# A change to a kernel

A Trainium2 kernel in raw Bass. Each change is traced through the code before it is run; then its result is given, and at the end why.

## The inputs

From the reference program:

~~~python
D_MODEL = 1024
BATCH = 1
SEQ = 256
DEPTH = 2
PLE_DIM = 256
D_MIX = D_MODEL
CONV_WIDTH = D_MIX // 4
CONV_GROUPS = 4
CONV_KERNEL = 31
SSD_WIDTH = D_MIX // 2
SSD_HEADDIM = 64
SSD_HEADS = SSD_WIDTH // SSD_HEADDIM
SSD_NGROUPS = 2
SSD_STATE = 128
SSD_CONV = 4
SSD_CHUNK = 128
MLA_HEADS = 4
MLA_NOPE_DIM = 64
MLA_ROPE_DIM = 32
MLA_V_DIM = D_MIX // 4 // MLA_HEADS
MLA_WIDTH = MLA_HEADS * MLA_V_DIM
MLA_Q_RANK = D_MODEL // 4
MLA_KV_RANK = D_MODEL // 8
ROPE_BASE = 10000.0
Q_BLOCK = 128
D_FF = 7 * D_MODEL // 2
N_EXPERTS = 8
TOP_K = 2
MOE_BLOCK = 128
N_DENSE = (DEPTH + 1) // 2
N_MOE = DEPTH // 2
CONV_IN = 2 * CONV_WIDTH
SSD_XBC = SSD_WIDTH + 2 * SSD_NGROUPS * SSD_STATE
IN_COLS = CONV_IN + SSD_WIDTH + SSD_XBC + SSD_HEADS + MLA_Q_RANK + MLA_KV_RANK + MLA_ROPE_DIM
RMS_EPS = 1e-6
LN_EPS = 1e-5
kernel_name = 'hybrid_conv_ssd_mla_moe_ple_trunk'
~~~

The reference program's inputs, by name, type and shape:

~~~text
x: float32 [1, 256, 1024]
p: float32 [2, 1, 256, 256]
positions: int32 [1, 256]
attn_norm_g: float32 [2, 1024]
w_in: float32 [2, 1024, 2472]
conv_dw_w: float32 [2, 31, 256]
conv_dw_b: float32 [2, 256]
conv_ln_g: float32 [2, 256]
conv_ln_b: float32 [2, 256]
ssd_conv_w: float32 [2, 4, 1024]
ssd_conv_b: float32 [2, 1024]
ssd_dt_bias: float32 [2, 8]
ssd_a_log: float32 [2, 8]
ssd_d: float32 [2, 8]
ssd_norm_g: float32 [2, 512]
mla_q_norm_g: float32 [2, 256]
mla_w_uq: float32 [2, 256, 384]
mla_kv_norm_g: float32 [2, 128]
mla_w_ukv: float32 [2, 128, 512]
w_out: float32 [2, 1024, 1024]
ffn_norm_g: float32 [2, 1024]
dense_w_gate: float32 [1, 1024, 3584]
dense_w_up: float32 [1, 1024, 3584]
dense_w_down: float32 [1, 3584, 1024]
moe_router: float32 [1, 1024, 8]
moe_w_gate: float32 [1, 8, 1024, 3584]
moe_w_up: float32 [1, 8, 1024, 3584]
moe_w_down: float32 [1, 8, 3584, 1024]
ple_norm_g: float32 [2, 1024]
ple_w_gate: float32 [2, 1024, 1024]
ple_w_proj: float32 [2, 256, 1024]
final_norm_g: float32 [1024]
~~~

## The kernel

This version passes the check below. Parts that the changes do not touch are left out, as marked.

~~~python
from contextlib import ExitStack
import numpy as np
import concourse.bass as bass
from concourse import mybir
F32 = mybir.dt.float32
F32R = mybir.dt.float32r
I32 = mybir.dt.int32
U32 = mybir.dt.uint32
ALU = mybir.AluOpType
ACT = mybir.ActivationFunctionType
AX = mybir.AxisListType
P = 128
D = 1024
KT = D // P
SEQ = 256
NT = SEQ // P
DEPTH = 2
# ... lines 18 to 61 left out
PAIRS = NE // 2
# ... lines 63 to 77 left out
def trunk(nc, params, x, p, positions, w_in, w_uq, w_ukv, w_out, dense_g, dense_u, dense_d, router,
          moe_g, moe_u, moe_d, ple_g, ple_p, final_g, out):
    with ExitStack() as ctx:
# ... lines 81 to 96 left out
        par = sb("par", CONST_N + DEPTH * LAYER_N)
# ... lines 98 to 107 left out
        psum = ctx.enter_context(nc.psum_tensor("psum", [P, 8, 512], F32))
# ... lines 109 to 114 left out
        def lp(L, name, i=0, n=1):
# ... lines 116 to 196 left out
        pT_hi = arena_a_r[:, 0:2 * SEQ].rearrange("p (k s) -> p k s", k=2)
        pT_lo = arena_a_r[:, 2 * SEQ:4 * SEQ].rearrange("p (k s) -> p k s", k=2)
# ... lines 199 to 238 left out
        x_hi_ready, y_hi_ready, conv_hi_ready, h_hi_ready, p_hi_ready, rt_ready = (sem(n) for n in (
            "x_hi_ready", "y_hi_ready", "conv_hi_ready", "h_hi_ready", "p_hi_ready", "rt_ready"))
# ... lines 241 to 263 left out
        class Banks:
# ... lines 265 to 269 left out
            def fill(self, pe, name, b):
                if self.count[b]:
                    pe.wait_ge(self.free[b], self.count[b])
                self.count[b] += 1
                self.uses[name] = (b, self.count[b])
                return psum[:, b, :]
            def is_full(self, name):
                return self.full[self.uses[name][0]]
            def filled(self, eng, name):
                b, n = self.uses[name]
                eng.wait_ge(self.full[b], n)
                return psum[:, b, :]
            def is_free(self, name):
                return self.free[self.uses[name][0]]
            def taken(self, name):
                b, n = self.uses[name]
                return self.free[b], n
        banks = Banks()
# ... lines 288 to 290 left out
        hT_full, hT_free, d_full, ysb_ready, sc_full, sc_free, xg_full, xg_free, consts_ready = (sem(n) for n in (
            "hT_full", "hT_free", "d_full", "ysb_ready", "sc_full", "sc_free", "xg_full", "xg_free",
# ... lines 293 to 301 left out
        def sc_done(i, n):
            return i * 4 + n + 1
        def xg_done(i, k, half=0):
# ... lines 305 to 363 left out
        def _(pe):
# ... lines 365 to 389 left out
            xTp, pTp = (xT_hi, xT_lo), (pT_hi, pT_lo)
            def transpose_x(key, added=None, bank0=0):
                for b in range(4):
                    o = banks.fill(pe, (key, b), bank0 + b)
                    for q in range(2):
                        for t in range(NT):
                            kt = 2 * b + q
                            c = q * SEQ + t * P
                            if added and kt % 4 == 0:
                                pe.wait_ge(*added(t, kt // 4))
                            by = ident if added else diag[:, t, :]
                            last = mm(o[:, c:c + P], h[:, t, kt * P:kt * P + P], by, start=True, stop=True)
                    last.then_inc(banks.is_full((key, b)), 1)
                    xT_banks[b] = banks.taken((key, b))
# ... lines 404 to 411 left out
            def channels_by_tokens(key, b):
                exact = EXACT[len(last_reader)]
                w = unit()
                o = banks.fill(pe, key, b)
# ... lines 416 to 428 left out
            def half_product(keys, bs, n, i):
                exact = EXACT[len(last_reader)]
                w = unit()
                for t in range(NT):
                    o = banks.fill(pe, keys[t], bs[t]) if i == 0 else psum[:, bs[t], :]
# ... lines 434 to 451 left out
            def mixers(L):
# ... lines 453 to 459 left out
                o = banks.fill(pe, ("cqT", L), 4)
# ... lines 461 to 465 left out
                o = banks.fill(pe, ("ckvT", L), 5)
# ... lines 467 to 473 left out
                for t in range(NT):
                    key = ("q", L, t)
                    o = banks.fill(pe, key, 2 + t)
# ... lines 477 to 479 left out
                for t in range(NT):
                    o = banks.fill(pe, ("kv", L, t), 4 + t)
# ... lines 482 to 489 left out
                for n, (buf, name) in enumerate(((qf, "qT"), (kf, "kT"))):
                    for t in range(NT):
                        o = banks.fill(pe, (name, L, t), 2 * n + t)
# ... lines 493 to 496 left out
                o = banks.fill(pe, ("acs", L), 4)
# ... lines 498 to 501 left out
                for t in range(NT):
                    o = banks.fill(pe, ("xtok", L, t), (5, 0)[t])
# ... lines 504 to 509 left out
                o = banks.fill(pe, ("cb", L), 1)
# ... lines 511 to 516 left out
                o = banks.fill(pe, ("btok", L), 4)
# ... lines 518 to 523 left out
                o = banks.fill(pe, ("sc", L, 0), 2)
# ... lines 525 to 527 left out
                for j in range(2):
                    key = ("sc", L, 1 + j)
                    o = banks.fill(pe, key, (3, 0)[j])
# ... lines 531 to 535 left out
                for t in range(NT):
                    for g in range(SG):
                        key = ("seg", L, t, g)
                        o = banks.fill(pe, key, (5, 4, 1, 2)[2 * t + g])
# ... lines 540 to 546 left out
                o = banks.fill(pe, ("prT", L, 0), 3)
# ... lines 548 to 551 left out
                for j in range(2):
                    key = ("prT", L, 1 + j)
                    o = banks.fill(pe, key, (0, 5)[j])
# ... lines 555 to 561 left out
                o = banks.fill(pe, ("st", L), 4)
# ... lines 563 to 566 left out
                for t in range(NT):
                    pe.wait_ge(*banks.taken(("xtok", L, t)))
                    key = ("yd", L, t)
                    o = banks.fill(pe, key, 1 + t)
# ... lines 571 to 577 left out
                o = banks.fill(pe, ("yo", L), 6)
# ... lines 579 to 583 left out
                o = banks.fill(pe, ("mean", L), 5)
# ... lines 585 to 588 left out
                o = banks.fill(pe, ("pv", L), 7)
# ... lines 590 to 595 left out
                def y_transposed(j, b):
                    key = ("yT", L, j)
                    o = banks.fill(pe, key, b)
# ... lines 599 to 606 left out
                o = banks.fill(pe, ("var", L), 5)
# ... lines 608 to 614 left out
                for i, pair in enumerate(OUT_ORDER):
# ... lines 616 to 622 left out
                    for n, key in enumerate(keys):
                        t, half = divmod(n, 2)
                        if i == 0:
                            acc[key] = banks.fill(pe, key, (7, 4, 5, 6)[n])
# ... lines 627 to 635 left out
            def hidden_T(cb):
                for t in range(NT):
                    key = ("hT", cb, t)
                    pe.wait_ge(*banks.taken(("u", cb, t)))
                    o = banks.fill(pe, key, 4 + t)
# ... lines 641 to 643 left out
            def dense():
                for cb in range(NCB):
                    tokens_by_channels([("g", cb, t) for t in range(NT)], (0, 1), FB)
                    if cb:
                        hidden_T(cb - 1)
                    tokens_by_channels([("u", cb, t) for t in range(NT)], (2, 3), FB)
                keys = [(t, half) for t in range(NT) for half in range(2)]
                acc = {key: banks.fill(pe, ("d", *key), b) for key, b in zip(keys, (6, 7, 0, 1))}
                for j in range(DOWN_UNITS):
                    w = unit()
                    if j == 1:
                        hidden_T(NCB - 1)
                    for t in range(NT):
                        pe.wait_ge(*banks.taken(("hT", j // 2, t)))
                    for t, half in keys:
                        for q in range(2):
                            kt = 2 * j + q
                            last = product(acc[t, half], at((hT_hi, hT_lo), ALLP, kt, slice(t * P, t * P + P)),
                                           at(w, ALLP, q, slice(half * 512, half * 512 + 512)),
                                           kt == 0, kt == FKT - 1)
                        if j == DOWN_UNITS - 1:
                            last.then_inc(banks.is_full(("d", t, half)), 1)
# ... lines 666 to 674 stand in the diff
                last.then_inc(banks.is_full(("pT", L)), 1)
                if L:
# ... lines 677 to 682 stand in the diff
                    for t in range(NT):
                        key = ("pp", L, half, t)
                        o = banks.fill(pe, key, (0 if L else 4) + 2 * half + t)
                        for k in range(2):
# ... lines 687 to 701 stand in the diff
            for L in range(DEPTH):
                pe.wait_ge(xs_ready, 2 * (L + 1))
                transpose_x(("n", 3 * L))
                mixers(L)
                if L == DEPTH - 1:
                    pe.wait_ge(gain_diag, KT)
                    for half in range(2):
                        o = banks.fill(pe, ("gain", half), 7 - half)
                        mm(o, ones, heavy_y[:, half * 512:half * 512 + 512], start=True, stop=True).then_inc(
                            banks.is_full(("gain", half)), 1)
                transpose_x(("n", 3 * L + 1), lambda t, half: banks.taken(("o", L, t, half)))
                if L == 0:
                    dense()
                    ple(0)
            pe.wait_ge(rt_ready, 1)
            o = banks.fill(pe, ("lgT",), 4)
            for kt in range(KT):
                wait_xT(kt)
                last = product(o[0:NE, 0:SEQ], at((rt_hi, rt_lo), ALLP, kt), at(xTp, ALLP, kt), kt == 0, kt == KT - 1)
            last.then_inc(banks.is_full(("lgT",)), 1)
            pe.wait_ge(*banks.taken(("lgT",)))
            o = banks.fill(pe, ("lg",), 5)
# ... lines 724 to 727 left out
            o = banks.fill(pe, ("rank",), 4)
# ... lines 729 to 780 left out
            def down_unit(i, k, j):
                w = moe_unit(i, k, DOWN0 + j, 2)
                if j == 0 and k:
                    pe.wait_ge(sc_free, sc_done(i, 3))
# ... lines 785 to 816 left out
            def light_gT(i, ch, q0):
                if q0 == 0:
# ... lines 819 to 821 left out
                    else:
                        pe.wait_ge(sc_free, sc_done(i, 0))
# ... lines 824 to 826 left out
            def light_uT(i, ch, q0):
                if q0 == 0:
# ... lines 829 to 831 left out
                    else:
                        pe.wait_ge(sc_free, sc_done(i, 1))
# ... lines 834 to 890 left out
                    down_unit(i, 1, j)
                    if j == 1:
                        light_uT(i, NCH - 1, 0)
                        pe.wait_ge(sel_ready, step_done(i + 1, 0))
                    if j == 6:
                        pe.wait_ge(hx_ready, i * NCH + NCH)
                    if 1 < j < 2 + KT:
                        gather(i + 1, 0, j - 2)
            pe.wait_ge(sel_ready, 1)
            for kt in range(KT):
                gather(0, 0, kt)
            pe.wait_ge(consts_ready, 1)
            pe.wait_ge(flag_ready, 1)
            n_iter = pe.value_load(order[0:1, 0:1], min_val=PAIRS, max_val=2 * PAIRS)
            for i in range(PAIRS - 1):
                heavy(i)
                light(i)
            with pe.Fori(PAIRS - 1, n_iter) as i:
                heavy(i)
                light(i)
            def after_unit(c, k):
# ... lines 912 to 918 stand in the diff
                    w = after_unit(1 + 2 * half + i, HALF_K)
                    for t in range(NT):
                        o = banks.fill(pe, keys[t], bs[t]) if i == 0 else psum[:, bs[t], :]
                        for q in range(HALF_K):
                            kt = HALF_K * i + q
                            wait_xT(kt)
                            last = product(o, at(xTp, ALLP, kt, slice(t * P, t * P + P)), at(w, ALLP, q),
                                           kt == 0, kt == KT - 1)
                        if i:
                            last.then_inc(banks.is_full(keys[t]), 1)
                    if i == 0:
                        last.then_inc(unit_used, 1)
            used_before_moe.append(used[0])
        def moe_reader(i, k, c):
            if c == EXPERT_UNITS - 1:
                return d_full, d_done(i, k, 1)
            if c in GROUP_ENDS:
                n = GROUP_ENDS.index(c)
                return (g_full, u_full)[n % 2], ch_done(i, k, n // 2)
            before = c - sum(1 for n in GROUP_ENDS if n < c)
            return unit_used, i * (2 * MOE_USED) + k * MOE_USED + used_before_moe[0] + before + 1
        def after_reader(c, n_iter):
# ... lines 941 to 944 left out
            return unit_used, n_iter * (2 * MOE_USED) + used_before_moe[0] + 1
        @block.sync
        def _(sp):
# ... lines 948 to 957 left out
            n_iter = sp.value_load(order[0:1, 0:1], min_val=PAIRS, max_val=2 * PAIRS)
# ... lines 959 to 974 left out
            with sp.Fori(PAIRS - 1, n_iter) as i:
                experts(i)
            for c, u in enumerate(after_moe):
                sp.wait_ge(lo_ready, unit_of(n_iter, 0, c) - SLOTS + 1)
# ... lines 979 to 986 left out
        def _(pool):
            pool.dma_start(pos_i[:, :], positions).then_inc(pos_in, 16)
            for L in range(DEPTH):
# ... lines 990 to 996 left out
                if L == DEPTH - 1:
# ... lines 998 to 1003 left out
            pool.wait_ge(*banks.taken(("pT", DEPTH - 1)))
            pool.dma_start(gfin, final_g.rearrange("(a n) -> a n", a=1).to_broadcast([P, D])).then_inc(gfin_in, 16)
        @block.scalar
        def _(act):
# ... lines 1008 to 1016 left out
            def warm_up():
                warmings[0] += 1
                A(warm, const("ones", 1), ACT.Sqrt).then_inc(table_in, 1)
            def warmed():
                act.wait_ge(table_in, warmings[0])
            def square(k, i, quarters):
                t, half, there = quarters[i]
                act.wait_ge(*there)
                if i == 3:
                    act.wait_ge(sumsq, 4 * k + 1)
                A(squares[i % 3], h[:, t, half * 512:half * 512 + 512], ACT.Square,
                  accum_out=ss[:, 2 * t + half:2 * t + half + 1]).then_inc(sumsq, 1)
            def norm(k, quarters, squared=0):
                if k:
                    warm_up()
                for i in range(squared, 4):
                    square(k, i, quarters)
# ... lines 1034 to 1057 left out
            def mixers(L):
                f = L * (N0 - NF)
                o = banks.filled(act, ("conv", L, 1))
                A(csq.rearrange("p m s -> p (m s)"), o, ACT.Sigmoid).then_inc(banks.is_free(("conv", L, 1)), 1)
# ... lines 1062 to 1066 left out
                warm_up()
# ... lines 1068 to 1077 left out
                def take_xbc(j):
# ... lines 1079 to 1083 left out
                    A(xpad[:, 2 * j:2 * j + 2, SCONV - 1:], o.rearrange("p (m s) -> p m s", m=2), ACT.Copy).then_inc(
                        banks.is_free(("xbc", L, j)), 1)
# ... lines 1086 to 1093 left out
                last.then_inc(banks.is_free(("cqT", L)), 1)
                o = banks.filled(act, ("ckvT", L))
                A(ckvT, o[:, 0:SEQ], ACT.Copy, scale=lp(L, "kvg")).then_inc(banks.is_free(("ckvT", L)), 1)
# ... lines 1097 to 1105 left out
                for t in range(NT):
                    o = banks.filled(act, ("q", L, t))
                    A(qf[:, t, :, :], o[:, 0:MH * QD].rearrange("p (h d) -> p h d", h=MH), ACT.Copy).then_inc(
                        banks.is_free(("q", L, t)), 1)
                for t in range(NT):
                    o = banks.filled(act, ("kv", L, t)).rearrange("p (h d) -> p h d", h=MH)
                    A(kf[:, t, :, 0:NOPE], o[:, :, 0:NOPE], ACT.Copy)
                    A(vs[:, t, :, :], o[:, :, NOPE:], ACT.Copy).then_inc(banks.is_free(("kv", L, t)), 1)
# ... lines 1114 to 1118 left out
                for name, buf in (("qT", qT), ("kT", kT)):
                    for t in range(NT):
                        o = banks.filled(act, (name, L, t))
                        A(buf[0:QD, :, t * P:t * P + P], o[0:QD, :].rearrange("p (h s) -> p h s", h=MH),
                          ACT.Copy).then_inc(banks.is_free((name, L, t)), 1)
                o = banks.filled(act, ("btok", L))
                A(btok.rearrange("p g n -> p (g n)"), o[:, 0:SG * SN], ACT.Copy).then_inc(
                    banks.is_free(("btok", L)), 1)
# ... lines 1127 to 1140 left out
                for t in range(NT):
                    o = banks.filled(act, ("z", L, t))
                    A(z[:, t, :], o, ACT.Silu).then_inc(banks.is_free(("z", L, t)), 1)
                split(f + 11)
                for j in range(3):
                    o = banks.filled(act, ("prT", L, j))
                    A(prT_f[:, j * 512:(j + 1) * 512], o, ACT.Copy).then_inc(banks.is_free(("prT", L, j)), 1)
                o = banks.filled(act, ("st", L))
                A(st, o, ACT.Copy).then_inc(banks.is_free(("st", L)), 1)
                warm_up()
# ... lines 1151 to 1170 left out
                A(csq.rearrange("p m s -> p (m s)"), o, ACT.Sqrt, bias=eps_ln).then_inc(
                    banks.is_free(("var", L)), 1)
# ... lines 1173 to 1186 left out
            for L in range(DEPTH):
# ... lines 1188 to 1196 left out
                warm_up()
                o_added = [(t, half, banks.taken(("o", L, t, half))) for t, half in quarters]
                for i in range(4):
                    square(3 * L + 1, i, o_added)
# ... lines 1201 to 1204 left out
                if L == 0:
                    act.wait_ge(rstd_ready, 1)
                    h_done = [(t, half, banks.taken(("d", t, half))) for t, half in quarters]
                    for c in range(EXPERT_UNITS):
                        cb = c // 4
                        if c < 4 * NCB and c % 4 == 1:
                            for t in range(NT):
# ... lines 1212 to 1214 left out
                                A(dsg[:, t, :], o, ACT.Silu, scale=rstd[:, t:t + 1]).then_inc(banks.is_free(("g", cb, t)), 1)
# ... lines 1216 to 1222 left out
                else:
# ... lines 1224 to 1226 left out
                    n_iter = act.value_load(order[0:1, 0:1], min_val=PAIRS, max_val=2 * PAIRS)
# ... lines 1228 to 1301 left out
                                light_take(i, ch, 1)
                            elif c in (8, 16, 24):
                                light_silu(i, ch - 1)
                            elif c == 14:
                                take_gates(i, 1)
                            elif c in (13, 21, 29):
                                light_hi(i, ch - 1 if c < 24 else 2)
                            elif c == 30:
                                light_silu(i, NCH - 1)
                            elif c == 34:
                                light_hi(i, NCH - 1)
                                take_heavy(i + 1, 0)
                            elif c == 38:
                                take_heavy(i + 1, 1)
                            if c == EXPERT_UNITS - 1:
                                take_y(i, 1)
                            split(N0 + c + SPLITS, i, 1, moe_reader(i, 1, c))
                    for i in range(PAIRS - 1):
                        heavy_step(i)
                        light_step(i)
                    with act.Fori(PAIRS - 1, n_iter) as i:
# ... lines 1323 to 1336 stand in the diff
                def first_half_squares():
                    for i in range(2):
                        square(3 * L + 3, i, h_added)
                def gates(half):
                    for t in range(NT):
                        o = banks.filled(act, ("pg", L, half, t))
                        buf = sg if half == 0 else hs
                        A(buf[:, t, :], o, ACT.Sigmoid, scale=rstd[:, t:t + 1]).then_inc(banks.is_free(("pg", L, half, t)), 1)
                f = NF + EXPERT_UNITS
                if L == 0:
                    split(f + 3)
                    gates(0)
                    split(f + 4)
                    first_half_squares()
                    split(N0 - NF + 1)
                    gates(1)
                else:
                    split(N0 + 3, n_iter, 0, after_reader(0, n_iter))
                    split(N0 + 4, n_iter, 0, after_reader(1, n_iter))
                    gates(0)
                    first_half_squares()
                    gates(1)
            norm(3 * DEPTH, h_added, squared=2)
        @block.vector
        def _(dve):
# ... lines 1362 to 1367 left out
            def means_of(k, by_half=False):
                for t in range(NT):
                    i = t if by_half else 2 * t
                    dve.wait_ge(sumsq, 4 * k + i + 1)
                    V.tensor_scalar(ms[:, t:t + 1], ss[:, 2 * t:2 * t + 1], 1.0 / D, RMS_EPS, ALU.mult,
                                    ALU.add).then_inc(ms_ready, 1)
# ... lines 1374 to 1380 left out
            def norm(k, by_half=False):
                means_of(k, by_half)
# ... lines 1383 to 1391 left out
            def rest(lo, exact, hi, gain=None):
                if gain is None:
                    return V.tensor_tensor(lo, exact, f32(hi), ALU.subtract)
                return V.scalar_tensor_tensor(out=lo, in0=exact, scalar=gain, in1=f32(hi), op0=ALU.mult,
                                              op1=ALU.subtract)
            def take_xT(k, L, gain):
# ... lines 1398 to 1403 left out
                for b in range(4):
# ... lines 1405 to 1408 left out
                    for q in range(2):
                        kt = 2 * b + q
                        last = rest(xT_lo[:, kt, :], o[:, q * SEQ:q * SEQ + SEQ], xT_hi[:, kt, :], lp(L, gain, kt))
                    last.then_inc(banks.is_free((("n", k), b)), 1)
# ... lines 1413 to 1444 left out
            def mixers(L):
# ... lines 1446 to 1449 left out
                def conv_taps(j0, j1):
                    for j in range(j0, j1):
                        for m in range(2):
                            src, w, o = cpad[:, m, j:j + SEQ], lp(L, "cw", m * CK + j), cacc[:, m, :]
                            if j == 0:
                                ins = V.tensor_scalar(o, src, w, lp(L, "cb", m), ALU.mult, ALU.add)
                            else:
                                ins = V.scalar_tensor_tensor(out=o, in0=src, scalar=w, in1=o, op0=ALU.mult,
                                                             op1=ALU.add)
                        if j == CK - 1:
                            ins.then_inc(conv_ready, 1)
                        else:
                            step(ins)
                def xbc_taps(j):
                    dve.wait_ge(*banks.taken(("xbc", L, j)))
                    for i in range(SCONV - 1):
                        for m in (2 * j, 2 * j + 1):
                            o = xbcT[:, m, :]
                            ins = V.scalar_tensor_tensor(out=o, in0=xpad[:, m, i:i + SEQ],
                                                         scalar=lp(L, "sw", m * SCONV + i), in1=o,
                                                         op0=ALU.mult, op1=ALU.add)
                        if i < SCONV - 2:
                            step(ins)
                    ins.then_inc(xtap_ready, 1)
                if L == 0:
                    angles()
                dve.wait_ge(*banks.taken(("conv", L, 1)))
                o = banks.filled(dve, ("conv", L, 0))
# ... lines 1478 to 1485 stand in the diff
                for t in range(NT):
                    ins = V.tensor_tensor(dtx[:, t * SH:t * SH + SH], so[t][:, 0:SH], lp(L, "dtb", 0, SH), ALU.add)
                step(ins)
                V.scalar_tensor_tensor(out=dtn, in0=dtx, scalar=-1.0, in1=dtx, op0=ALU.mult, op1=ALU.min).then_inc(
                    dtn_ready, 1)
                for t in range(NT):
                    V.tensor_copy(sm[:, t, S_KR:S_KR + ROPE], so[t][:, S_KR:S_KR + ROPE])
                dve.wait_ge(lrm_ready, L + 1)
                step(V.reciprocal(lrs, lrm))
                for t in range(NT):
                    V.tensor_scalar(sm[:, t, S_CQ:S_CQ + QRANK], so[t][:, S_CQ:S_CQ + QRANK], lrs[:, t:t + 1],
                                    None, ALU.mult)
                    V.tensor_scalar(sm[:, t, S_CKV:S_CKV + KVRANK], so[t][:, S_CKV:S_CKV + KVRANK],
                                    lrs[:, 2 + t:3 + t], None, ALU.mult).then_inc(banks.is_free(("sm", L, t)), 1)
# ... lines 1500 to 1508 stand in the diff
                dve.wait_ge(dtl_ready, L + 1)
                step(V.tensor_tensor(dtc, dtl, dtc, ALU.subtract))
                step(V.scalar_tensor_tensor(out=dt, in0=dtx, scalar=0.0, in1=dtc, op0=ALU.max, op1=ALU.add))
                dve.wait_ge(nega_ready, L + 1)
                for t in range(NT):
                    last = V.scalar_tensor_tensor(out=adt[:, t * SH:t * SH + SH], in0=dt[:, t * SH:t * SH + SH],
                                                  scalar=-1.0, in1=nega, op0=ALU.mult, op1=ALU.mult)
                last.then_inc(adt_ready, 1)
                xbc_taps(1)
                if L == 0:
                    dve.wait_ge(trig_ready, 1)
                c3 = cos_t.rearrange("p (t r) -> p t r", t=NT)
                s3 = sin_t.rearrange("p (t r) -> p t r", t=NT)
                tmp = [ctmp[:, i * NT * HR:(i + 1) * NT * HR].rearrange("p (t r) -> p t r", t=NT) for i in range(4)]
                step(rotate(sm[:, :, S_KR:S_KR + HR], sm[:, :, S_KR + HR:S_KR + ROPE], c3, s3, *tmp))
                for t in range(NT):
# ... lines 1525 to 1531 stand in the diff
                    s_ = s3[:, t:t + 1, :].to_broadcast([P, MH, HR])
                    tmp = [xdd[:, i * MH * HR:(i + 1) * MH * HR].rearrange("p (h r) -> p h r", h=MH)
                           for i in range(4)]
                    last = rotate(qf[:, t, :, NOPE:NOPE + HR], qf[:, t, :, NOPE + HR:], ct, s_, *tmp)
# ... lines 1536 to 1545 stand in the diff
                V.tensor_tensor(dst, acs[:, 2 * SH:], acs[:, 0:SH], ALU.subtract).then_inc(acsd_ready, 1)
                for t in range(NT):
                    o = banks.filled(dve, ("xtok", L, t))
                    V.tensor_tensor(heads(xd[:, t, :]), heads(o), bc(dt[:, t * SH:t * SH + SH], SHD), ALU.mult)
                    V.tensor_tensor(heads(dx[:, t, :]), heads(o), bc(lp(L, "dskip", 0, SH), SHD),
                                    ALU.mult).then_inc(banks.is_free(("xtok", L, t)), 1)
                    dve.wait_ge(*banks.taken(("xtok", L, t)))
                o = banks.filled(dve, ("cb", L))
                V.tensor_tensor(cbm.rearrange("p t g l -> p (t g) l"), o.rearrange("p (a l) -> p a l", l=P),
                                tri.unsqueeze(1).to_broadcast([P, NT * SG, P]), ALU.mult).then_inc(
                                    banks.is_free(("cb", L)), 1)
                scale = float(QD) ** -0.5
                o = banks.filled(dve, ("sc", L, 0))
                step(V.scalar_tensor_tensor(out=sc[0], in0=heads(o, MH), scalar=scale,
                                            in1=mask[:, P:].unsqueeze(1).to_broadcast([P, MH, P]),
                                            op0=ALU.mult, op1=ALU.add))
                V.tensor_reduce(rden[:, 0:4], sc[0], AX.X, ALU.max).then_inc(banks.is_free(("sc", L, 0)), 1)
                dve.wait_ge(*banks.taken(("sc", L, 0)))
                V.tensor_scalar(nm[:, 0:4], rden[:, 0:4], -1.0, None, ALU.mult).then_inc(score_ready, 1)
                for j in range(2):
                    o = banks.filled(dve, ("sc", L, 1 + j))
# ... lines 1567 to 1570 left out
                    V.tensor_reduce(rden[:, 4 + 2 * j:6 + 2 * j], v, AX.X, ALU.max).then_inc(
                        banks.is_free(("sc", L, 1 + j)), 1)
                    dve.wait_ge(*banks.taken(("sc", L, 1 + j)))
                V.tensor_scalar(nm[:, 4:8], rden[:, 4:8], -1.0, None, ALU.mult).then_inc(score_ready, 1)
                for t in range(NT):
                    for g in range(SG):
# ... lines 1577 to 1582 left out
                        last.then_inc(banks.is_free(("seg", L, t, g)), 1)
# ... lines 1584 to 1591 left out
                conv_taps(24, CK)
                for t in range(NT):
                    o = banks.filled(dve, ("yd", L, t))
                    V.tensor_tensor(ytok[:, t, 0:SSDW], o, dx[:, t, :], ALU.add).then_inc(
                        banks.is_free(("yd", L, t)), 1)
                o = banks.filled(dve, ("yo", L))
                V.tensor_tensor(heads(xdd), heads(o), bc(ea, SHD), ALU.mult).then_inc(banks.is_free(("yo", L)), 1)
# ... lines 1599 to 1606 left out
                V.tensor_tensor(c2, c2, o, ALU.subtract).then_inc(banks.is_free(("mean", L)), 1)
# ... lines 1608 to 1613 left out
                last.then_inc(banks.is_free(("pv", L)), 1)
# ... lines 1615 to 1622 left out
                def take_yT(j, n):
                    dve.wait_ge(y_hi_ready, 3 * L + n)
                    o = banks.filled(dve, ("yT", L, j))
                    for q in range(2):
                        m = 2 * j + q
                        last = rest(yT_lo[:, 2 + m, :], o[:, q * SEQ:q * SEQ + SEQ], yT_hi[:, 2 + m, :],
                                    lp(L, "sng", m) if j < 2 else None)
                    last.then_inc(banks.is_free(("yT", L, j)), 1)
# ... lines 1631 to 1638 left out
                rest(yT_lo[:, 0:2, :], csq, yT_hi[:, 0:2, :]).then_inc(yT_ready, 1)
                for i in range(13, 16 if L == 0 else 14):
                    split(f + i)
                for t in range(NT):
                    for half in range(2):
                        o = banks.filled(dve, ("o", L, t, half))
                        v = h[:, t, half * 512:half * 512 + 512]
                        V.tensor_tensor(v, v, o, ALU.add).then_inc(banks.is_free(("o", L, t, half)), 1)
            def embed(L, n_iter):
                f = NF + EXPERT_UNITS
                if L == 0:
                    split(f + 3)
                else:
                    split(N0 + 3, n_iter)
                    split(N0 + 4, n_iter)
                for half in range(2):
                    buf = sg if half == 0 else hs
                    for t in range(NT):
                        dve.wait_ge(*banks.taken(("pg", L, half, t)))
                        o = banks.filled(dve, ("pp", L, half, t))
                        V.tensor_tensor(buf[:, t, :], o, buf[:, t, :], ALU.mult).then_inc(
                            banks.is_free(("pp", L, half, t)), 1)
                        dve.wait_ge(*banks.taken(("pp", L, half, t)))
                        v = h[:, t, half * 512:half * 512 + 512]
# ... lines 1663 to 1668 stand in the diff
                o = banks.filled(dve, ("lg",))
                for t in range(NT):
                    last = V.tensor_scalar(logits[:, t * NE:t * NE + NE], o[:, t * NE:t * NE + NE], rstd[:, t:t + 1],
                                           None, ALU.mult)
                last.then_inc(banks.is_free(("lg",)), 1)
                dve.wait_ge(*banks.taken(("lg",)))
                blocks = [slice(t * 8, t * 8 + 8) for t in range(NT)]
                for c in blocks:
                    last = V.max(out=top[:, c], in_=logits[:, c])
                step(last)
                for c in blocks:
                    last = V.max_index(out=tinyi[:, c], in_max=top[:, c], in_values=logits[:, c])
                step(last)
                def pairs(v):
                    return v.rearrange("p (t e) -> p t e", t=NT)
                def each(v):
                    return v.unsqueeze(2).to_broadcast([P, NT, NE])
                tops = pairs(top)
                V.tensor_tensor(dv.unsqueeze(2), tops[:, :, 1:2], tops[:, :, 0:1], ALU.subtract).then_inc(dv_ready, 1)
                step(V.tensor_copy(pairs(topi), pairs(tinyi[:, :])[:, :, 0:2]))
                numbers = iota[:, 0:NE].unsqueeze(1).to_broadcast([P, NT, NE])
# ... lines 1690 to 1705 left out
                V.tensor_copy(table[:, 5, :], o[:, 2 * NE:3 * NE]).then_inc(banks.is_free(("rank",)), 1)
# ... lines 1707 to 1726 left out
                for half in range(2):
# ... lines 1728 to 1732 left out
                    last.then_inc(banks.is_free(("gain", half)), 1)
# ... lines 1734 to 1762 left out
                def take_heavy(i, half):
                    dve.wait_ge(moe_x_hi, xg_done(i, 0, half))
                    kts = slice(4 * half, 4 * half + 4)
                    rest(xg_lo[:, kts, :], psum[:, (0, 7)[half], :].rearrange("p (k s) -> p k s", k=4),
                         xg_hi[:, kts, :]).then_inc(xg_free, 1)
                def take_light(i):
                    dve.wait_ge(moe_x_hi, xg_done(i, 1))
                    rest(xl[:, :, 1, :], psum[:, 7, :].rearrange("p (k s) -> p k s", k=KT),
# ... lines 1771 to 1784 left out
                def heavy_rest(i, r):
                    dve.wait_ge(moe_h_hi, hT_done(i, 0, r))
                    rest(ehT_lo[:, 4 * r:4 * r + 4, :], psum[:, (4, 7)[r % 2], :].rearrange("p (k s) -> p k s", k=4),
                         ehT_hi[:, 4 * r:4 * r + 4, :]).then_inc(hT_free, 1)
                def light_rest(i, ch):
                    dve.wait_ge(moe_h_hi, hT_done(i, 1, ch))
                    n = 8 if ch < NCH - 1 else 4
                    rest(elT[:, 8 * ch:8 * ch + n, 1, :], hx[:, 0:n * LIGHT].rearrange("p (k s) -> p k s", k=n),
                         elT[:, 8 * ch:8 * ch + n, 0, :]).then_inc(hT_free, 1)
                def add_back(i, n):
                    t, half = divmod(n, 2)
                    dve.wait_ge(sc_full, sc_done(i, n))
                    v = h[:, t, half * 512:half * 512 + 512]
                    V.tensor_tensor(v, v, psum[:, SCATTER[n], :], ALU.add).then_inc(sc_free, 1)
# ... lines 1799 to 1805 left out
                n_iter = dve.value_load(order[0:1, 0:1], min_val=PAIRS, max_val=2 * PAIRS)
# ... lines 1807 to 1838 left out
                            add_back(i, (3, 5, 7, 14).index(c))
                        elif c == 9:
                            build_sel(i + 1, 0)
                        elif c in (11, 19):
                            light_gated(i, ch - 1)
                        elif c in (13, 21):
                            light_rest(i, ch - 1)
                        elif c == 27:
                            light_gated(i, NCH - 2)
                        elif c == 29:
                            light_rest(i, NCH - 2)
                        elif c == 32:
                            light_gated(i, NCH - 1)
                        elif c == 34:
                            light_rest(i, NCH - 1)
                            take_heavy(i + 1, 0)
                        elif c == 38:
                            take_heavy(i + 1, 1)
                for i in range(PAIRS - 1):
                    heavy_step(i)
                    light_step(i)
# ... lines 1860 to 1865 stand in the diff
            V.memset(eps_rms, RMS_EPS)
            V.memset(eps_ln, LN_EPS).then_inc(eps_ready, 1)
            dve.wait_ge(params_in, 16)
            n_iter = None
            for L in range(DEPTH):
                f = NF + L * (N0 - NF)
                norm(3 * L, by_half=L > 0)
                if L:
                    split(f - NF + 1)
                take_xT(3 * L, L, "g_attn")
                for g in range(1 + L, 4):
                    split(f - NF + g)
                mixers(L)
                means_of(3 * L + 1)
                if L == 0:
                    split(f + 2)
                take_xT(3 * L + 1, L, "g_ffn")
                rstd_of(3 * L + 1)
                if L == 0:
                    dve.wait_ge(wsmall_in, 48)
                    step(V.tensor_copy(rt_hi, rt_v))
                    rest(rt_lo, rt_v, rt_hi).then_inc(rt_ready, 1)
                    for c in range(EXPERT_UNITS):
                        cb = c // 4
                        if c < EXPERT_UNITS - 1:
                            split(f + c + SPLITS)
                        if c < 4 * NCB and c % 4 == 3:
                            for t in range(NT):
                                dve.wait_ge(*banks.taken(("g", cb, t)))
                                o = banks.filled(dve, ("u", cb, t))
                                V.scalar_tensor_tensor(out=dhs[:, t, :], in0=o, scalar=rstd[:, t:t + 1],
                                                       in1=dsg[:, t, :], op0=ALU.mult, op1=ALU.mult).then_inc(
                                                           banks.is_free(("u", cb, t)), 1)
                        if (4 < c < 4 * NCB and c % 4 == 1) or c == 4 * NCB:
                            for t in range(NT):
                                dve.wait_ge(h_hi_ready, NT * (cb - 1) + t + 1)
                                o = banks.filled(dve, ("hT", cb - 1, t))
                                w = (slice(None), slice(4 * cb - 4, 4 * cb), slice(t * P, t * P + P))
                                rest(hT_lo[w], o.rearrange("p (k s) -> p k s", k=4), hT_hi[w]).then_inc(
                                    banks.is_free(("hT", cb - 1, t)), 1)
                    for t in range(NT):
                        for half in range(2):
                            o = banks.filled(dve, ("d", t, half))
                            v = h[:, t, half * 512:half * 512 + 512]
# ... lines 1910 to 1922 stand in the diff
            means_of(k, by_half=True)
            rstd_of(k)
            dve.wait_ge(gfin_in, 16)
            for t in range(NT):
                for c in (slice(0, 512), slice(512, D)):
                    V.scalar_tensor_tensor(out=xs[:, t, c], in0=h[:, t, c], scalar=rstd[:, t:t + 1], in1=gfin[:, c],
                                           op0=ALU.mult, op1=ALU.mult).then_inc(out_ready, 1)
def _constants():
    i = np.arange(P)
    group = (i[:, None] // 64 == i[None, :] // 64) / np.float32(64)
    mask = np.zeros((P, 2 * P))
    mask[:, P:] = np.where(i[:, None] >= i[None, :], 0.0, NEG)
    inv = np.float32(10000.0) ** (-np.arange(0, ROPE, 2, dtype=np.float32) / np.float32(ROPE))
    parts = [np.eye(P), i[:, None] <= i[None, :], np.ones((P, P)), group, np.tile(i, (P, 1)), mask,
             np.tile(inv, (P, 1))]
    return [a.astype(np.float32) for a in parts]
def _by_partition(a):
    a = np.asarray(a)
    return np.moveaxis(a.reshape(a.shape[:-1] + (-1, P)), -1, 0)
def _spread(a):
    return np.broadcast_to(np.asarray(a)[None], (P,) + np.asarray(a).shape)
def kernel(**inputs):
# ... lines 1945 to 1948 left out
    for L in range(DEPTH):
# ... lines 1950 to 1971 left out
~~~

## The check

Each version is built for the chip and then run in the instruction-level simulator with its race detector on. The run must end, and the outputs must be finite and agree with the reference within bounds. A version can fail by a data race, a semaphore race, a deadlock, NaN or inf, wrong values, a read of memory that it has not written, or a refusal by the build. The simulator fills memory that was never written with NaN and refuses most reads of bytes that still belong to an earlier tile.

## Change 1, to the kernel above

~~~diff
--- before.py
+++ after.py
@@ -666,9 +666,14 @@
                     if j < DOWN_UNITS - 1:
                         unit_done(last)
                 unit_done(key=("d", 1, 1))
+            def ple_x(L):
+                if L:
+                    transpose_x(("n", 3 * L + 2), lambda t, half: (sc_free, sc_done(n_iter, 3 if half else 2 * t)), 4)
+                else:
+                    transpose_x(("n", 3 * L + 2), lambda t, half: banks.taken(("d", t, half)))
             def ple_p(L, w):
                 pe.wait_ge(ptok_in, 16 * (L + 1))
-                o = banks.fill(pe, ("pT", L), 3)
+                o = banks.fill(pe, ("pT", L), 3 if L else 5)
                 for k in range(2):
                     for t in range(NT):
                         last = tr(o[:, k * SEQ + t * P:k * SEQ + t * P + P], ptok[:, t, k * P:k * P + P], ident)
@@ -677,6 +682,7 @@
                     pe.wait_ge(xg_free, xg_done(n_iter, 0, 1))
                     for n in range(4):
                         scatter(n_iter - 1, 1, n, True, True)
+                ple_x(L)
                 pe.wait_ge(*banks.taken(("pT", L)))
                 w = w()
                 for half in range(2):
@@ -687,15 +693,9 @@
                             last = product(o, at(pTp, ALLP, k, slice(t * P, t * P + P)),
                                            at(w, ALLP, k, slice(half * 512, half * 512 + 512)), k == 0, k == 1)
                         last.then_inc(banks.is_full(key), 1)
-            def ple_x(L):
-                if L:
-                    transpose_x(("n", 3 * L + 2), lambda t, half: (sc_free, sc_done(n_iter, 2 * t + half)), 4)
-                else:
-                    transpose_x(("n", 3 * L + 2), lambda t, half: banks.taken(("d", t, half)))
             def ple(L):
                 ple_p(L, unit)
                 unit_done(key=("pp", L, 1, 1))
-                ple_x(L)
                 for half in range(2):
                     tokens_by_channels([("pg", L, half, t) for t in range(NT)], ((0, 1), (2, 3))[half], 512)
             pe.wait_ge(params_in, 16)
@@ -912,7 +912,6 @@
                 pe.wait_ge(lo_ready, unit_of(n_iter, 0, c) + 1)
                 return tuple(part(b, N0 + c).rearrange("p (k n) -> p k n", k=k) for b in (w_hi, w_lo))
             ple_p(1, lambda: after_unit(0, 2))
-            ple_x(1)
             for half in range(2):
                 keys, bs = [("pg", 1, half, t) for t in range(NT)], ((4, 5), (6, 7))[half]
                 for i in range(2):
@@ -1323,14 +1322,14 @@
                         heavy_step(i)
                         light_step(i)
                     h_done = [(*divmod(n, 2), (sc_free, sc_done(n_iter, n))) for n in range(4)]
-                warm_up()
                 o = banks.filled(act, ("pT", L))
                 A(pT_hi, o.rearrange("p (k s) -> p k s", k=2), ACT.Copy).then_inc(p_hi_ready, 1)
-                for i in range(4):
-                    square(3 * L + 2, i, h_done)
                 if L == 0:
                     split(f + EXPERT_UNITS + 2)
                 take_xT(3 * L + 2, L, "g_ple")
+                warm_up()
+                for i in range(4):
+                    square(3 * L + 2, i, h_done)
                 roots(3 * L + 2, h_done)
                 act.wait_ge(rstd_ready, 2 * L + 2)
                 h_added = [(t, half, (h_ready, 4 * L + 2 * half + t + 1)) for half in range(2) for t in range(NT)]
@@ -1478,8 +1477,9 @@
                 V.tensor_tensor(cpad[:, :, CK - 1:], o.rearrange("p (m s) -> p m s", m=2),
                                 csq, ALU.mult).then_inc(banks.is_free(("conv", L, 0)), 1)
                 dve.wait_ge(*banks.taken(("conv", L, 0)))
+                conv_taps(0, 1)
                 split(f + 4)
-                conv_taps(0, 3)
+                conv_taps(1, 8)
                 split(f + 5)
                 dve.wait_ge(lss_ready, 4 * (L + 1))
                 so = [banks.filled(dve, ("sm", L, t)) for t in range(NT)]
@@ -1500,9 +1500,9 @@
                 dve.wait_ge(dte_ready, L + 1)
                 V.tensor_scalar(dtu, dte, 1.0, None, ALU.add).then_inc(dtu_ready, 1)
                 dve.wait_ge(dtu_ready, L + 1)
-                conv_taps(3, 8)
+                conv_taps(8, 13)
                 xbc_taps(0)
-                conv_taps(8, 12)
+                conv_taps(13, 17)
                 step(V.scalar_tensor_tensor(out=dtc, in0=dtu, scalar=-1.0, in1=dte, op0=ALU.add, op1=ALU.subtract))
                 step(V.reciprocal(dtn, dtu))
                 step(V.tensor_tensor(dtc, dtc, dtn, ALU.mult))
@@ -1525,7 +1525,7 @@
                     V.tensor_copy(kf[:, t, :, NOPE:],
                                   sm[:, t, S_KR:S_KR + ROPE].unsqueeze(1).to_broadcast([P, MH, ROPE]))
                 xbc_taps(2)
-                conv_taps(12, 14)
+                conv_taps(17, 19)
                 for t in range(NT):
                     dve.wait_ge(*banks.taken(("q", L, t)))
                     ct = c3[:, t:t + 1, :].to_broadcast([P, MH, HR])
@@ -1536,10 +1536,9 @@
                     if t < NT - 1:
                         step(last)
                 last.then_inc(qk_ready, 1)
-                conv_taps(14, 19)
+                conv_taps(19, 24)
                 xbc_taps(3)
                 split(f + 10)
-                conv_taps(19, 24)
                 o = banks.filled(dve, ("acs", L))
                 V.tensor_copy(acs, o[:, 0:3 * SH]).then_inc(banks.is_free(("acs", L)), 1)
                 dve.wait_ge(*banks.taken(("acs", L)))
@@ -1663,6 +1662,10 @@
                         V.tensor_tensor(v, v, buf[:, t, :], ALU.add).then_inc(h_ready, 1)
                     if L == 0 and half == 0:
                         split(f + 4)
+            def take_pT(L):
+                dve.wait_ge(p_hi_ready, L + 1)
+                o = banks.filled(dve, ("pT", L))
+                rest(pT_lo, o.rearrange("p (k s) -> p k s", k=2), pT_hi).then_inc(banks.is_free(("pT", L)), 1)
             def experts():
                 o = banks.filled(dve, ("lgT",))
                 V.tensor_copy(logitsT, o[0:NE, 0:SEQ]).then_inc(banks.is_free(("lgT",)), 1)
@@ -1860,6 +1863,7 @@
                 with dve.Fori(PAIRS - 1, n_iter) as i:
                     heavy_step(i)
                     light_step(i)
+                take_pT(DEPTH - 1)
                 for n in range(4):
                     add_back(n_iter, n)
                 return n_iter
@@ -1910,13 +1914,12 @@
                             V.tensor_tensor(v, v, o, ALU.add).then_inc(banks.is_free(("d", t, half)), 1)
                 else:
                     n_iter = experts()
-                dve.wait_ge(p_hi_ready, L + 1)
-                o = banks.filled(dve, ("pT", L))
-                rest(pT_lo, o.rearrange("p (k s) -> p k s", k=2), pT_hi).then_inc(banks.is_free(("pT", L)), 1)
-                means_of(3 * L + 2)
+                if L == 0:
+                    take_pT(L)
                 if L == 0:
                     split(f + EXPERT_UNITS + 2)
                 take_xT(3 * L + 2, L, "g_ple")
+                means_of(3 * L + 2)
                 rstd_of(3 * L + 2)
                 embed(L, n_iter)
             k = 3 * DEPTH
~~~

### Trace

1. Hunks in order.
- PE `ple_x` is defined earlier. For L=1 its wait for half 1 becomes `sc_done(n_iter, 3)` instead of `2*t+half`.
- `ple_p`: the pT bank for L=0 goes from 3 to 5. `ple_x(L)` now runs before the wait on `banks.taken(("pT", L))` and before the pp products, and the two old calls are removed.
- ACT: `warm_up` and the four squares move after `take_xT(3L+2)`.
- DVE: the conv taps are regrouped around `split(f+4)`, `xbc_taps` and `split(f+10)`.
- DVE: a new `take_pT` runs before the final four `add_back` calls for L=1, and in its old place for L=0. `means_of` moves after `take_xT`.

2. Conv taps. The new ranges are 0-1, 1-8, 8-13, 13-17, 17-19, 19-24 and the unchanged 24-31. All 31 taps appear once and in order. Tap 0 initialises `cacc` through `tensor_scalar`, and each later tap is followed by `step`; `conv_ready` is incremented only at j=30. Tap 0 reads `cpad`, and the line just above it is `dve.wait_ge(*banks.taken(("conv", L, 0)))`, which covers that write. The tap now precedes `split(f+4)`; the address of `cacc` is left out. No tap waits on another engine, so longer runs only delay DVE. Values are unchanged.

3. Layer 0 banks. d uses (6, 7, 0, 1) and the last hT uses 4 and 5. pT now fills bank 5 and `fill` waits for hT(NCB-1, 1) to be taken. The x transposes fill 0 to 3: bank 0 waits for d(1,0), bank 1 for d(1,1), banks 2 and 3 for the last u. Then pp fills 4, 5, 6, 7, and bank 5 waits for pT to be taken. Would bank 3 have blocked? With pT there the fourth transpose would need pT taken; bank 5 removes even that. pg then fills 0 to 3 after the transposes are taken. All are closed by `pe.wait_ge(self.free[b], self.count[b])`.

4. Layer 0 progress. PE: pT, transposes, wait for pT taken, products, pg. ACT: pT_hi, split, take_xT, squares, roots. DVE: d additions, `take_pT`, split, take_xT, `means_of`, `rstd_of`. `take_pT` needs `p_hi_ready`, which ACT gives after pT full. The split of unit `f + EXPERT_UNITS + 2` appears, from `split(N0 + c + SPLITS, ..., moe_reader(i, 1, c))`, to wait on the reader SPLITS units before it. The DVE loop covers up to `EXPERT_UNITS - 2 + SPLITS`, so SPLITS is 3 and that reader is the last down unit, already issued. `split(f+3)` later needs the pp unit, which PE completes without needing the roots. No cycle is found.

5. Squares and means. Does DVE wait for squares that ACT delays behind something DVE owes? `means_of(3L+2)` follows DVE's take_xT, and ACT's squares follow ACT's take_xT. ACT's take_xT feeds DVE through `x_hi_ready`, not the reverse. ACT's roots need `ms_ready`, which DVE gives afterwards. `warm_up` still precedes the roots, and the sumsq values 4k+1 to 4k+4 are unchanged. The squares now write their scratch while xT is live; could they overlap xT? `first_half_squares` already writes `squares[0]` and `squares[1]` between the two gate halves, while PE still needs xT for half 1. `squares[2]` is not shown by this, and its address is left out.

6. Layer 1 data in h. PE transposes `h[:, t, kt*P:...]`. At kt=0, t=0 it waits for n=0; at t=1 for n=2; at kt=4 for n=3 for both t. `add_back` n covers t=n//2, half=n%2. Blocks kt 0 to 3 need n=0 and n=2; blocks 4 to 7 need n=1 and n=3. `sc_free` is incremented in DVE order, so value `n_iter*4 + 4` includes n=1. Every h block is final before it is read.

7. Layer 1 banks. Previously pT taken came after all four add_backs, and so protected banks 0 to 7. Now pT taken precedes them. pp in banks 0 to 3 follows `ple_x` on PE, which has waited for `sc_done(n_iter, 3)`, so all scatter banks are read out. Banks 6 and 7 are written after the same wait. Bank 4 is first written after n=0 and bank 5 after n=2. This is safe if no later scatter uses bank 4 and the last does not use bank 5. `SCATTER` is left out. The changed wait, 3 in place of 1 for (t=0, half=1), fits a scatter bank of 6 or 7 being protected. Earlier MoE readers on DVE are done: `xg_done(n_iter, 0, 1)` is the last take in the DVE loop.

8. Layer 1 progress. DVE after its loop waits for `p_hi_ready` 2; ACT after its loop waits only for pT full, which PE gives before the scatters. DVE then adds back as PE's scatters fill `sc_full`. PE waits on `sc_free`, transposes, then waits for a pT taken already given. `after_unit(0, 2)` relies on splits made in the loop. No wait cycle appears.

9. SBUF reuse for layer 1. pT_lo is now written possibly while PE scatters. pT_hi already was written after pT full only, with no scatter wait, in the neighbouring half of `arena_a`. What the lo half overlaps is left out. xT is written after the transposes, so all scatters precede it on PE; the Trainium skill says matmuls start and complete in program order. However, xT may now be written before the pp products read pT, which the old order forbade. Does xT lie in `arena_a`? The xT allocation is left out; the printed lines show no such overlap.

10. Pool: `pool.wait_ge(*banks.taken(("pT", DEPTH - 1)))` guards the gfin DMA. That count can now arrive before the final scatters and add_backs. If `gfin` covered a scatter operand, this would be a race. pT taken still implies that the ACT and DVE loops and all earlier PE work have ended. The place of `gfin` is left out, so this stays open.

11. Names and operands. `ple_x` is defined before `ple_p`; `n_iter` is bound before `ple_p(1, ...)`; `take_pT` is defined before `experts` is called. L=1 calls it once, in `experts`, and L=0 once. Its operands are the same as in the removed lines: one PSUM input and one SBUF input, with an SBUF output. The bank release increments stay one per use.

12. Weighing. No shown line gives a fault: banks, semaphore counts and h values agree. The riskiest new accesses are the early writes to banks 4 and 5 and the earlier gfin DMA, both resting on unseen placement; a data race is the likeliest failure. For the rest of layer 1, the wait for `sc_done(n_iter, 3)` before PE goes on to the products closes the removed ordering. The forecast is a pass.

Verdict before the run: it passes the check (chance of passing: 70 in 100).

### Result

The version passed the check.

## Why change 1 passed

A near version failed with a data race:

~~~text
PsumBankConflict: PSUM bank conflict (core 0): PE WRITE(psum) and the earlier DVE READ(psum) both use PSUM bank 6, partitions 0-31, and nothing orders them: the earlier instruction is DVE instruction #1102 and engine PE is only synchronized with DVE instructions through #1101.
Prior Instruction I-14521 : DVE TensorTensor wait:S[sc_full]>=R[DVE_tmp_14518] out=[dt.float32@h_set+1536:[[2048, 128], [1, 512]]] in=[dt.float32@h_set+1536:[[2048, 128], [1, 512]], dt.float32@psum_set+3072:[[4096, 128], [1, 512]]] op=AluOpType.add  update:S[sc_free]++1
[cut]
~~~

From that version to this one (the hunks that bear on the fault; 3 others are left out):

~~~diff
--- before.py
+++ after.py
@@ -667,7 +667,12 @@
                         unit_done(last)
                 unit_done(key=("d", 1, 1))
+            def ple_x(L):
+                if L:
+                    transpose_x(("n", 3 * L + 2), lambda t, half: (sc_free, sc_done(n_iter, 3 if half else 2 * t)), 4)
+                else:
+                    transpose_x(("n", 3 * L + 2), lambda t, half: banks.taken(("d", t, half)))
             def ple_p(L, w):
                 pe.wait_ge(ptok_in, 16 * (L + 1))
-                o = banks.fill(pe, ("pT", L), 3)
+                o = banks.fill(pe, ("pT", L), 3 if L else 5)
                 for k in range(2):
                     for t in range(NT):
@@ -678,4 +683,5 @@
                     for n in range(4):
                         scatter(n_iter - 1, 1, n, True, True)
+                ple_x(L)
                 pe.wait_ge(*banks.taken(("pT", L)))
                 w = w()
@@ -688,13 +694,7 @@
                                            at(w, ALLP, k, slice(half * 512, half * 512 + 512)), k == 0, k == 1)
                         last.then_inc(banks.is_full(key), 1)
-            def ple_x(L):
-                if L:
-                    transpose_x(("n", 3 * L + 2), lambda t, half: (sc_free, sc_done(n_iter, 2 * t + half)), 4)
-                else:
-                    transpose_x(("n", 3 * L + 2), lambda t, half: banks.taken(("d", t, half)))
             def ple(L):
                 ple_p(L, unit)
                 unit_done(key=("pp", L, 1, 1))
-                ple_x(L)
                 for half in range(2):
                     tokens_by_channels([("pg", L, half, t) for t in range(NT)], ((0, 1), (2, 3))[half], 512)
~~~

The weak place is PSUM bank 6. With `take_pT(DEPTH - 1)` ahead of the four `add_back` calls, `pe.wait_ge(*banks.taken(("pT", L)))` no longer implies that the scatters have been read. In the kernel before the change `pT` was taken after `experts()` returned, so that wait covered them.

`transpose_x` with base 4 first writes bank 6 for b=2, at kt=4, t=0. The near version waited there on `2 * t + half` = 1, after an earlier wait on n=2. So PE had seen DVE only through n=2.

The message matches: psum offset 3072 / 512 is bank 6, and h offset 1536 is t=1, half=1, which is n=3. DVE #1102 is that read, and PE was synchronized only through #1101. In this version `3 if half else 2 * t` makes PE wait on `sc_done(n_iter, 3)` = 4·n_iter + 4 before it writes bank 6, then bank 7. With `ple_x(L)` moved ahead of them, the products into banks 0 to 3 come after the same wait.

The rule comes from the message and the Trainium skill on PSUM: two engines must be ordered on one bank and quadrant, whatever the addresses. The pass says nothing further about the chip.

The trace in hindsight. Steps 6 and 7 decided it: they found that pT taken now precedes the adds, and that wait value n=3 protects banks 6 and 7. `SCATTER` was left out; the message shows only that its entry 3 is 6, so the last scatter does not use bank 5. The other entries stay unprinted, but the pass reports no conflict on banks 4 and 5.

Step 2, "each later tap is followed by `step`", is false for j=30, which takes `then_inc(conv_ready, 1)` instead.

Step 4 inferred `SPLITS` and the split waits. Steps 9 and 10 left the SBUF places of pT_lo, xT and `gfin` open, and step 5 that of `squares[2]`; the pass shows that the detector found no race there.

To carry over. When a consumer's release is moved ahead of other reads on its engine, recheck every later PSUM bank write that relied on that release, and give it a wait on the last read of that bank, not merely on the data it transposes.
